# Dilated mixer: merge of the three groups' outputs spread over later steps, one half at a time

A Trainium2 kernel in Tile, reviewed for correctness before it was run.

## The reference

~~~python
import math
import jax
import jax.numpy as jnp
from jax import lax
import numpy as np
D_MODEL = 1024
BATCH = 1
SEQ = 1024
DEPTH = 2
N_MIXERS = 2
N_MLA_LAYERS = (DEPTH + 1) // 2
N_DIL_LAYERS = DEPTH // 2
MLA_HEADS = 16
MLA_NOPE = 64
MLA_ROPE = 32
MLA_QK = MLA_NOPE + MLA_ROPE
MLA_V = 64
Q_LORA = 3 * D_MODEL // 8
KV_LORA = D_MODEL // 4
MLA_IN = Q_LORA + KV_LORA + MLA_ROPE
ROPE_THETA = 10000.0
Q_BLOCK = 128
DIL_GROUPS = ((128, 1), (512, 4), (2048, 16))
N_DIL_GROUPS = len(DIL_GROUPS)
DIL_HEADS = 16
DIL_HEAD_DIM = 64
DIL_IN = N_DIL_GROUPS * 3 * DIL_HEADS * DIL_HEAD_DIM
N_BUCKETS = 32
MAX_DISTANCE = 1024
D_FF = 4 * D_MODEL
N_MOD = 6
EPS = 1e-6
kernel_name = "hybrid_mla_dilated_encoder"
def rms_norm(x, g):
    xf = x.astype(jnp.float32)
    y = xf * lax.rsqrt(jnp.mean(xf * xf, axis=-1, keepdims=True) + EPS)
    return (y * g.astype(jnp.float32)).astype(x.dtype)
def rope(x, pos):
    half = x.shape[-1] // 2
    inv = 1.0 / (ROPE_THETA ** (jnp.arange(half, dtype=jnp.float32) / half))
    ang = pos.astype(jnp.float32)[..., None] * inv
    ang = ang.reshape(ang.shape[:2] + (1,) * (x.ndim - 3) + (half,))
    cos, sin = jnp.cos(ang), jnp.sin(ang)
    x1 = x[..., :half].astype(jnp.float32)
    x2 = x[..., half:].astype(jnp.float32)
    out = jnp.concatenate([x1 * cos - x2 * sin, x2 * cos + x1 * sin], axis=-1)
    return out.astype(x.dtype)
def t5_bucket(rel):
    nb = N_BUCKETS // 2
    max_exact = nb // 2
    ret = jnp.where(rel > 0, nb, 0)
    n = jnp.abs(rel)
    nf = jnp.maximum(n, 1).astype(jnp.float32)
    large = max_exact + (jnp.log(nf / max_exact) / math.log(MAX_DISTANCE / max_exact)
                         * (nb - max_exact)).astype(jnp.int32)
    large = jnp.minimum(large, nb - 1)
    return ret + jnp.where(n < max_exact, n, large)
def dense_attention(q, k, v, scale):
    B, S, H, Dk = q.shape
    nq = S // Q_BLOCK
    qb = jnp.moveaxis(q.reshape(B, nq, Q_BLOCK, H, Dk), 1, 0)
    def block(qi):
        s = jnp.einsum('bqhd,bkhd->bhqk', qi, k, preferred_element_type=jnp.float32) * scale
        p = jax.nn.softmax(s, axis=-1).astype(v.dtype)
        return jnp.einsum('bhqk,bkhd->bqhd', p, v)
    o = lax.map(block, qb)
    return jnp.moveaxis(o, 0, 1).reshape(B, S, H, v.shape[-1])
def mla_mixer(h, pos, w_in, g_qa, w_qb, g_kva, w_kvb, g_q, g_k, w_o):
    B, S, _ = h.shape
    proj = h @ w_in
    q_lat = proj[..., :Q_LORA]
    kv_lat = proj[..., Q_LORA:Q_LORA + KV_LORA]
    k_rope = rope(proj[..., Q_LORA + KV_LORA:], pos)
    q = (rms_norm(q_lat, g_qa) @ w_qb).reshape(B, S, MLA_HEADS, MLA_QK)
    kv = (rms_norm(kv_lat, g_kva) @ w_kvb).reshape(B, S, MLA_HEADS, MLA_NOPE + MLA_V)
    q = jnp.concatenate([q[..., :MLA_NOPE], rope(q[..., MLA_NOPE:], pos)], axis=-1)
    k = jnp.concatenate([kv[..., :MLA_NOPE],
                         jnp.broadcast_to(k_rope[:, :, None, :], (B, S, MLA_HEADS, MLA_ROPE))],
                        axis=-1)
    v = kv[..., MLA_NOPE:]
    q = rms_norm(q, g_q)
    k = rms_norm(k, g_k)
    o = dense_attention(q, k, v, MLA_QK ** -0.5)
    return o.reshape(B, S, MLA_HEADS * MLA_V) @ w_o
def _to_residues(t, dilation):
    B, S = t.shape[:2]
    L = S // dilation
    t = t.reshape((B, L, dilation) + t.shape[2:])
    t = jnp.moveaxis(t, 2, 1)
    return t.reshape((B * dilation, L) + t.shape[3:])
def _from_residues(t, batch, dilation):
    L = t.shape[1]
    t = t.reshape((batch, dilation, L) + t.shape[2:])
    t = jnp.moveaxis(t, 1, 2)
    return t.reshape((batch, L * dilation) + t.shape[3:])
def dilated_group(q, k, v, pos, bias_table, window, dilation):
    B, S, H, Dh = q.shape
    half = window // (2 * dilation)
    blk = half
    L = S // dilation
    nb = -(-L // blk)
    Lp = nb * blk
    padq = Lp - L
    N = B * dilation
    qr, kr, vr, pr = (_to_residues(t, dilation) for t in (q, k, v, pos))
    qb = jnp.pad(qr, ((0, 0), (0, padq), (0, 0), (0, 0))).reshape(N, nb, blk, H, Dh)
    def key_blocks(t):
        pad = [(0, 0), (blk, padq + blk)] + [(0, 0)] * (t.ndim - 2)
        t = jnp.pad(t, pad).reshape((N, nb + 2, blk) + t.shape[2:])
        return jnp.concatenate([t[:, :-2], t[:, 1:-1], t[:, 2:]], axis=2)
    kb, vb, pk = key_blocks(kr), key_blocks(vr), key_blocks(pr)
    pq = jnp.pad(pr, ((0, 0), (0, padq))).reshape(N, nb, blk)
    qi = jnp.arange(nb)[:, None] * blk + jnp.arange(blk)[None, :]
    ki = jnp.arange(nb)[:, None] * blk - blk + jnp.arange(3 * blk)[None, :]
    valid = ((ki[:, None, :] >= 0) & (ki[:, None, :] < L)
             & (jnp.abs(qi[:, :, None] - ki[:, None, :]) <= half))
    bucket = t5_bucket(pk[:, :, None, :] - pq[:, :, :, None])
    bias = jnp.moveaxis(bias_table[bucket], -1, 2).astype(jnp.float32)
    s = jnp.einsum('nbqhd,nbkhd->nbhqk', qb, kb,
                   preferred_element_type=jnp.float32) * (DIL_HEAD_DIM ** -0.5) + bias
    s = jnp.where(valid[None, :, None], s, -jnp.inf)
    lse = jax.nn.logsumexp(s, axis=-1)
    p = jnp.exp(s - lse[..., None]).astype(v.dtype)
    o = jnp.einsum('nbhqk,nbkhd->nbqhd', p, vb).reshape(N, Lp, H, Dh)[:, :L]
    lse = jnp.moveaxis(lse, 2, 3).reshape(N, Lp, H)[:, :L]
    return _from_residues(o, B, dilation), _from_residues(lse, B, dilation)
def dilated_mixer(h, pos, w_in, g_q, g_k, rel_bias, w_o):
    B, S, _ = h.shape
    proj = (h @ w_in).reshape(B, S, N_DIL_GROUPS, 3, DIL_HEADS, DIL_HEAD_DIM)
    outs, lses = [], []
    for gi, (window, dilation) in enumerate(DIL_GROUPS):
        q = rms_norm(proj[:, :, gi, 0], g_q[gi])
        k = rms_norm(proj[:, :, gi, 1], g_k[gi])
        v = proj[:, :, gi, 2]
        table = rel_bias[:, gi * DIL_HEADS:(gi + 1) * DIL_HEADS]
        o, lse = dilated_group(q, k, v, pos, table, window, dilation)
        outs.append(o)
        lses.append(lse)
    o_all = jnp.stack(outs, axis=0)
    wts = jax.nn.softmax(jnp.stack(lses, axis=0), axis=0)
    o = jnp.einsum('gbsh,gbshd->bshd', wts.astype(o_all.dtype), o_all)
    return o.reshape(B, S, DIL_HEADS * DIL_HEAD_DIM) @ w_o
def setup_inputs(seed: int = 0) -> dict:
    key = jax.random.key(seed)
    ks = jax.random.split(key, 24)
    f32 = jnp.float32
    nrm = lambda k, shape, s: jax.random.normal(k, shape, f32) * s
    gain = lambda k, shape: 1.0 + 0.05 * jax.random.normal(k, shape, f32)
    D = D_MODEL
    return {
        "x": nrm(ks[0], (BATCH, SEQ, D), 1.0),
        "c": nrm(ks[1], (BATCH, D), 1.0),
        "positions": jnp.broadcast_to(jnp.arange(SEQ, dtype=jnp.int32), (BATCH, SEQ)),
        "ada_w": nrm(ks[2], (DEPTH, D, N_MOD * D), 0.5 * D ** -0.5),
        "ada_b": nrm(ks[3], (DEPTH, N_MOD * D), 0.02),
        "norm_mix": gain(ks[4], (DEPTH, D)),
        "norm_mlp": gain(ks[5], (DEPTH, D)),
        "mlp_w1": nrm(ks[6], (DEPTH, D, D_FF), D ** -0.5),
        "mlp_w2": nrm(ks[7], (DEPTH, D_FF, D), D_FF ** -0.5),
        "mla_w_in": nrm(ks[8], (N_MLA_LAYERS, D, MLA_IN), D ** -0.5),
        "mla_g_qa": gain(ks[9], (N_MLA_LAYERS, Q_LORA)),
        "mla_w_qb": nrm(ks[10], (N_MLA_LAYERS, Q_LORA, MLA_HEADS * MLA_QK), Q_LORA ** -0.5),
        "mla_g_kva": gain(ks[11], (N_MLA_LAYERS, KV_LORA)),
        "mla_w_kvb": nrm(ks[12], (N_MLA_LAYERS, KV_LORA, MLA_HEADS * (MLA_NOPE + MLA_V)), KV_LORA ** -0.5),
        "mla_g_q": gain(ks[13], (N_MLA_LAYERS, MLA_QK)),
        "mla_g_k": gain(ks[14], (N_MLA_LAYERS, MLA_QK)),
        "mla_w_o": nrm(ks[15], (N_MLA_LAYERS, MLA_HEADS * MLA_V, D), (MLA_HEADS * MLA_V) ** -0.5),
        "dil_w_in": nrm(ks[16], (N_DIL_LAYERS, D, DIL_IN), D ** -0.5),
        "dil_g_q": gain(ks[17], (N_DIL_LAYERS, N_DIL_GROUPS, DIL_HEAD_DIM)),
        "dil_g_k": gain(ks[18], (N_DIL_LAYERS, N_DIL_GROUPS, DIL_HEAD_DIM)),
        "dil_w_o": nrm(ks[19], (N_DIL_LAYERS, DIL_HEADS * DIL_HEAD_DIM, D), (DIL_HEADS * DIL_HEAD_DIM) ** -0.5),
        "rel_bias": nrm(ks[20], (N_BUCKETS, N_DIL_GROUPS * DIL_HEADS), 0.3),
    }
def reference(x, c, positions, ada_w, ada_b, norm_mix, norm_mlp, mlp_w1, mlp_w2,
              mla_w_in, mla_g_qa, mla_w_qb, mla_g_kva, mla_w_kvb, mla_g_q, mla_g_k, mla_w_o,
              dil_w_in, dil_g_q, dil_g_k, dil_w_o, rel_bias):
    B, S, D = x.shape
    cond = jax.nn.silu(c)
    for i in range(DEPTH):
        mod = (cond @ ada_w[i] + ada_b[i]).reshape(B, N_MOD, D)
        shift1, scale1, gate1 = mod[:, 0, None, :], mod[:, 1, None, :], mod[:, 2, None, :]
        shift2, scale2, gate2 = mod[:, 3, None, :], mod[:, 4, None, :], mod[:, 5, None, :]
        h = rms_norm(x, norm_mix[i]) * (1 + scale1) + shift1
        j = i // N_MIXERS
        if i % N_MIXERS == 0:
            y = mla_mixer(h, positions, mla_w_in[j], mla_g_qa[j], mla_w_qb[j], mla_g_kva[j],
                          mla_w_kvb[j], mla_g_q[j], mla_g_k[j], mla_w_o[j])
        else:
            y = dilated_mixer(h, positions, dil_w_in[j], dil_g_q[j], dil_g_k[j], rel_bias, dil_w_o[j])
        x = x + gate1 * y
        h = rms_norm(x, norm_mlp[i]) * (1 + scale2) + shift2
        x = x + gate2 * (jnp.square(jax.nn.relu(h @ mlp_w1[i])) @ mlp_w2[i])
    return x
_drawn_inputs = setup_inputs
def setup_inputs(seed=0):
    import zlib
    import numpy as np
    out = dict(_drawn_inputs(seed))
    spreads = {}
    factors = {'norm_mix': 8.0,
     'mla_g_qa': 8.0,
     'mla_w_qb': 2.748,
     'mla_g_kva': 8.0,
     'mla_g_q': 8.0,
     'mla_g_k': 8.0,
     'dil_g_q': 8.0,
     'dil_g_k': 8.0,
     'rel_bias': 5.849}
    for name, (base, spread) in spreads.items():
        noise = np.random.default_rng([zlib.crc32(name.encode()), seed]).standard_normal(out[name].shape)
        drawn = base * np.exp(spread * noise) if base else spread * noise
        out[name] = jnp.asarray(drawn.astype(out[name].dtype))
    for name, factor in factors.items():
        out[name] = (out[name] * factor).astype(out[name].dtype)
    return out
~~~

## The kernel before

This version passed the check below.

Parts that the change does not touch are left out, as marked.

~~~python
import math
from contextlib import ExitStack
from fractions import Fraction
import concourse.bass as bass
import concourse.tile as tile
from concourse import mybir
from concourse.masks import make_identity
F32 = mybir.dt.float32
F32R = mybir.dt.float32r
F16 = mybir.dt.float16
BF16 = mybir.dt.bfloat16
I32 = mybir.dt.int32
AF = mybir.ActivationFunctionType
ALU = mybir.AluOpType
AX = mybir.AxisListType
PSUM = bass.MemoryType.PSUM
DRAM = bass.MemoryType.DRAM
P = 128
D = 1024
S = 1024
NT = 8
ND = 8
EPS = 1e-6
H = 16
QL, KL, NR = 384, 256, 32
QK = 96
FF = 4096
NEG = -1.0e30
ROPE_INV = [1.0, 0.5623413324356079, 0.3162277638912201, 0.17782793939113617, 0.10000000149011612,
# ... lines 30 to 32 left out
TURN = "0.15915494309189533576888376337251436203445964574045644874766734405889679763422653509011380276625308595607"
SIN = [6.283185307179272, -41.34170223990397, 81.60524914911338, -76.70584755192637, 42.058135154406145,
       -15.081487582176214, 3.6658800799569424]
class K:
    def __init__(self, ctx, tc, a, ng=29):
        self.ctx, self.tc, self.nc, self.a = ctx, tc, tc.nc, a
        nc = tc.nc
        self.cp = ctx.enter_context(tc.tile_pool(name="const", bufs=1))
        self.gp = ctx.enter_context(tc.tile_pool(name="gran", bufs=ng))
        self.tp = ctx.enter_context(tc.tile_pool(name="tmp", bufs=4))
        self.sp = ctx.enter_context(tc.tile_pool(name="small", bufs=4))
        nc.vector.memset(self.sp.tile([P, 32], F32, tag="pad", bufs=1, name="pad"), 0.0)
        self.dp = ctx.enter_context(tc.tile_pool(name="scratch", bufs=1, space=DRAM))
# ... lines 46 to 48 left out
    def aux(self, n):
        self.ax = ExitStack()
        self.ap = self.ax.enter_context(self.tc.tile_pool(name=self.nm("aux"), bufs=n, reuse_waits="tile"))
    def aux_end(self):
        self.ax.close()
    def X(self, name, shape=(P, 1024), dt=F32R):
        return self.ap.tile(list(shape), dt, tag="x", name=self.nm(name))
    def Z(self, name, shape=(P, 1024), dt=F32R):
        return (self.zp or self.ap).tile(list(shape), dt, tag="x", name=self.nm(name))
# ... lines 58 to 60 left out
    def G(self, name, shape=(P, 1024), dt=F32R):
        return self.gp.tile(list(shape), dt, tag="g", name=self.nm(name))
    def T(self, name, shape=(P, 512), dt=F32, tag="t2"):
        return self.tp.tile(list(shape), dt, tag=tag, name=self.nm(name))
    def sm(self, name, n, dt=F32, bufs=6):
        return self.sp.tile([P, n], dt, tag=f"s{n}", bufs=bufs, name=self.nm(name))
    def C(self, name, shape, dt=F32):
        return self.cp.tile(list(shape), dt, tag=name, name=name)
    def M(self, name, shape, dt=F32):
        return self.mp.tile(list(shape), dt, tag=name, name=name)
    def setup(self):
# ... lines 72 to 78 left out
        self.gates = self.dp.tile([4, 1024], F32, name="gates")
        self.onerow = self.dp.tile([1, S], F32, name="onerow")
# ... lines 81 to 125 left out
    def consts(self, psp):
        nc = self.nc
        ps = psp.tile([P, 512], F32, tag="b1", name=self.nm("psc"))
# ... lines 129 to 145 left out
    def ada_cols2(self, l, c, acc, psp, tag):
        ps = psp.tile([P, 512], F32, tag=tag, name=self.nm("psac"))
# ... lines 148 to 153 left out
    def pin_from(self, mark, engine=None):
        bb = self.nc.cur_bb.bb.instructions
        last = {}
        for n, i in enumerate(bb):
            prev, last[i.engine] = last.get(i.engine), i
            if n >= mark and prev is not None and engine in (None, i.engine):
                self.tc.add_manual_dep(i, prev.name, mybir.DependencyInfo(
# ... lines 161 to 177 left out
    def ada_end(self, l, s, acc, row, psp, tag):
        nc = self.nc
        PS = lambda: psp.tile([P, 512], F32, tag=tag, bufs={"m": 8, "t": 3}.get(tag), name=self.nm("psac"))
# ... lines 181 to 250 left out
    def xT(self, xh, d, psp, tag):
        ps = psp.tile([P, 512], F32, tag=tag, bufs={"h": 2, "m": 8}.get(tag), name=self.nm("pst"))
# ... lines 253 to 279 left out
    def h_steps(self, xs, mods, alloc=None, halloc=None, pin=False, act=False, keep=None):
        Hh, at = self.h_at()
        xh = []
        steps = [lambda psp, tag: xh.extend(self.xhat(xs, alloc, pin, act))]
        for d in range(ND):
            steps.append(lambda psp, tag, d=d: self.h_store(Hh, d, self.xT(xh, d, psp, tag), mods(), act=act or pin and d % 2 == 0,
                                                            alloc=halloc, keep=keep))
        return at, steps
    def h_forms(self, xs0, xs1, mods, xalloc):
# ... lines 289 to 294 left out
        def form(name, src, pin=False):
            g = [self.G("hf", (P, 2, 512)) for _ in range(2)]
            nc.scalar.activation(g[0], src, AF.Copy)
            lo = nc.vector.tensor_tensor(g[1], src, g[0].bitcast(F32), op=ALU.subtract)
# ... lines 299 to 361 left out
    def rope_tables(self):
# ... lines 363 to 365 left out
        N = 128
# ... lines 367 to 416 left out
    def rope(self, eng, out, x, cos, sin, n, name):
        u, w, u2, w2 = (self.mp.tile([P, n, 16], F32, tag=f"rp{n}", bufs=4, name=self.nm(name + k))
# ... lines 419 to 437 left out
    def mla(self, xs, ada0, xs1, mods, tail):
        nc, a, tc = self.nc, self.a, self.tc
        LT = [[[], []], [[], []]]
# ... lines 441 to 444 left out
        gq = self.M("gq", [QK, 1])
        def heads_load(hf, i):
            if i < 3:
                return self.load(a["mla_w_qb"][0, i * P : (i + 1) * P, hf * 768 : (hf + 1) * 768], (P, 768), "wqr")
            return self.load(a["mla_w_kvb"][0, (i - 3) * P : (i - 2) * P, hf * 1024 : (hf + 1) * 1024], (P, 1024), "wkvr")
        def heads_split(i, raw):
            n, alloc = (768, 768, 768, 1024, 1024)[i], self.X if i < 4 else self.G
# ... lines 452 to 456 left out
        with tc.tile_pool(name="psA", bufs=2, space=PSUM, reuse_waits="tile") as psp:
# ... lines 458 to 467 left out
            B1 = lambda name: psp.tile([P, 512], F32, tag="b1", name=self.nm(name))
            Q = lambda name: psp.tile([P, 512], F32, tag="q", bufs=4, name=self.nm(name))
            def psums(t):
                if t % 2 == 0:
                    psums.kv = psp.tile([P, 2, 256], F32, tag="kv", name=self.nm("psin"))
# ... lines 473 to 586 left out
        qkv = self.dp.tile([H, S, 256], F32, name="qkv")
        hw = [w0, []]
        heads, maxes = {}, {}
        md, ld, rd = (self.dp.tile([H, S], F32, name=x) for x in ("mrow", "lrow", "rrow"))
# ... lines 591 to 593 left out
        def prep(h, part, pt):
            hd = heads[h]
            if part == 0:
# ... lines 597 to 599 left out
                hd["v"] = self.mp.tile([P, 1040], F32R, tag="hv", bufs=3, name=self.nm("hv"))
# ... lines 601 to 636 left out
        with tc.tile_pool(name="psB", bufs=8, space=PSUM, reuse_waits="tile") as psp:
            B = lambda name: psp.tile([P, 512], F32, tag="b", name=self.nm(name))
            raw = None
            for hf in range(2):
                w = hw[hf]
                for t in range(NT):
                    ts = slice(t * P, (t + 1) * P)
# ... lines 644 to 677 left out
                    for b in range(2):
                        qr = st[b][:, :, 64:96]
                        self.rope(nc.gpsimd, qr, qr, *(self.cs[k][:, t : t + 1, :].broadcast_to([P, 4, 16])
                                                       for k in ("cos", "sin")), 4, "qr")
                        h0 = hf * 8 + b * 4
                        nc.sync.dma_start(out=qkv[h0 : h0 + 4, ts, :].rearrange("h t e -> t h e"), in_=st[b])
                    if hf == 0:
                        if t == 0:
                            latents(2, lats[2], 2, B("pslt"))
# ... lines 687 to 703 left out
        O = [[[None] * 4 for _ in range(2)] for _ in range(2)]
        oTd = self.dp.tile([4, 2, P, 2, 512], F32, name="moTd")
        OT = {}
        with tc.tile_pool(name="psC", bufs=2, space=PSUM, reuse_waits="tile") as psp:
            PT = lambda name: psp.tile([P, 512], F32, tag="t", bufs=3, name=self.nm(name))
            ps_av, ps_p = {}, {}
            def scores(n):
                h, kt = divmod(n, 8)
                hd = heads[h]
                ps = [psp.tile([P, 512], F32, tag="s", bufs=3, name=self.nm("pss")) for _ in range(2)]
# ... lines 714 to 731 left out
            def av(n):
                h, kt = divmod(n, 8)
                if kt == 0:
                    ps_av[h] = [psp.tile([P, 512], F32, tag="av", name=self.nm("pav")) for _ in range(2)]
# ... lines 736 to 791 left out
            N = 8 * H
# ... lines 793 to 850 left out
    def proj_res(self, O, order, wo, gate, xs, mods, xalloc, done, more, first=None):
        nc = self.nc
        with self.tc.tile_pool(name="psO", bufs=2 if first else 6, space=PSUM, reuse_waits="tile") as psp:
# ... lines 854 to 865 left out
            def Y():
                n = Y.n = Y.n + 1
                return (first if first and n % 6 < 4 else psp).tile([P, 512], F32, tag="y", name=self.nm("psy"))
# ... lines 869 to 910 left out
    def mlp7(self, l, early, R, steps, xd, out, more=(), nxt=None, keep=None):
        nc, a = self.nc, self.a
        NP = FF // 256
        tt = lambda o, x, y, op=ALU.add: nc.vector.tensor_tensor(o, x, y, op=op)
        uf = self.dp.tile([7, NP, P, 512], F32, name=f"uf{l}")
        UF = {n: i for i, n in enumerate(("L11", "S1", "L12", "L22", "S3", "S2", "S4"))}
        prod = [("L11", "R11"), ("L12", "R21"), ("S4", "R22"), ("L22", "T4"), ("S1", "T1"), ("S2", "T2"), ("S3", "T3")]
        order, order2 = ([prod[i - 1] for i in o] for o in ((1, 6, 2, 7, 5, 4, 3), (1, 6, 5, 2, 3, 7, 4)))
        with self.tc.tile_pool(name="psM", bufs=8, space=PSUM, reuse_waits="tile") as psp:
            M = lambda: psp.tile([P, 512], F32, tag="m", name=self.nm("psm"))
# ... lines 921 to 926 left out
            def w_sums(L, q):
                S = [self.X("ws", (P, 2, 4, P), F32) for _ in range(2)]
# ... lines 929 to 984 left out
            def d_form(i, g, ld):
# ... lines 986 to 988 left out
                def split(x):
                    r.extend(self.X("d" + k, (P, 2, 512)) for k in "hl")
                    self.split(*r[-2:], x)
                split(u)
# ... lines 993 to 1014 left out
            E = len(Ls)
# ... lines 1016 to 1021 left out
            N = len(seq)
# ... lines 1023 to 1142 left out
    def bias_check(self, psp):
        nc, a = self.nc, self.a
        self.HS = P * 257
        self.bias = [self.dp.tile([9, H, self.HS], F32, name=f"bias{g}") for g in range(3)]
# ... lines 1147 to 1154 left out
        ps = psp.tile([P, 512], F32, tag="b1", name=self.nm("pse"))
# ... lines 1156 to 1159 left out
        ps = psp.tile([P, 512], F32, tag="b1", name=self.nm("psp"))
# ... lines 1161 to 1170 left out
    def bias_setup(self, bp, pos):
        nc, a = self.nc, self.a
        nc.sync.dma_start(out=pos, in_=a["positions"].broadcast_to([pos.partition_size(), S]))
        bnd = bp.tile([P, 2], F32, tag="bnd", name=self.nm("bnd"))
        nc.sync.dma_start(out=bnd, in_=a["bounds"][:, 0:2])
        tab = bp.tile([P, 48], F32, tag="tab", name=self.nm("tab"))
# ... lines 1177 to 1179 left out
        for k in range(3):
            tb = bp.tile([P, 48], BF16, tag=f"tab{k}", name=self.nm("tabp"))
# ... lines 1182 to 1192 left out
    def bias_even(self, bp, psp, tag):
# ... lines 1194 to 1218 left out
        for g in range(3):
            ps = psp.tile([P, 512], F32, tag=tag, bufs=8, name=self.nm("psb"))
# ... lines 1221 to 1223 left out
            V = bp.tile([P, 257], F32, tag=f"bv{g}", name=self.nm("bv"))
# ... lines 1225 to 1227 left out
            f2 = self.bias[g][8] if g < 2 else self.dp.tile([H, self.HS], F32, name="f2")
# ... lines 1229 to 1241 left out
    def bias_any(self):
        nc, a, tc = self.nc, self.a, self.tc
        with tc.If(self.even == 0):
            with tc.tile_pool(name="gen", bufs=2) as gp, tc.tile_pool(name="gen1", bufs=1) as g1, \
                    tc.tile_pool(name="genp", bufs=3, space=PSUM) as psp:
                pos, bnd, parts = self.bias_setup(g1, g1.tile([P, S], I32, name="gpos"))
                msk = g1.tile([P, 2, 256], F32, name="msk")
                nc.sync.dma_start(out=msk, in_=a["bounds"][:, 2:514].rearrange("p (a b) -> p a b", a=2))
                for g, dil in enumerate((1, 4, 16)):
                    PAD = 256
                    pk = g1.tile([P, PAD + S + 512], I32, name=f"pk{g}", tag="pk")
# ... lines 1253 to 1257 left out
                    for k in range(3):
                        dm = g1.tile([P, H, 4], BF16, name=f"dm{g}{k}", tag=f"dm{k}")
# ... lines 1260 to 1264 left out
                    for t in range(NT):
# ... lines 1266 to 1275 left out
                        for j0 in range(64, 192, 32) if g == 2 else range(0, 256, 32):
                            dl = gp.tile([P, 8, P], I32, name=self.nm("gd"), tag="gd")
# ... lines 1278 to 1287 left out
                            fd = gp.tile([P, 8, P], F32, name=self.nm("gf"), tag="gf")
                            ft = gp.tile([P, 8, P], F32, name=self.nm("gt"), tag="gt")
                            X = gp.tile([P, 8, P], BF16, name=self.nm("gx"), tag="gx")
                            self.onehot(bnd, X, dl, fd, ft)
                            ps = psp.tile([P, 8, H, 4], F32, tag="b1", name=self.nm("psg"))
# ... lines 1293 to 1296 left out
                            bt = gp.tile([P, H, 8, 4], F32, name=self.nm("gb"), tag="gb")
# ... lines 1298 to 1337 left out
    def dil_v(self, xs, mods, at0, keep, w11, f11, vd):
# ... lines 1339 to 1343 left out
        hd = self.dp.tile([2, P, 2, 512], F32, name="h21")
        h0 = at0.tiles
        L = {f"L1{j + 1}": [[h0[k][2 * j + p] for k in range(2)] for p in range(2)] for j in range(2)}
        W = {(0, "11"): w11}
        F = {0: f11}
        V = {}
# ... lines 1350 to 1398 left out
        A, S = {}, {}
# ... lines 1400 to 1429 left out
        with self.tc.tile_pool(name="psV", bufs=8, space=PSUM, reuse_waits="tile") as psp:
# ... lines 1431 to 1435 left out
            for n, (g, i) in enumerate(seq):
# ... lines 1437 to 1460 left out
                ps = [psp.tile([P, 512], F32, tag="m", name=self.nm("psv")) for _ in range(4)]
# ... lines 1462 to 1488 left out
    def dil(self, at0, at1, tail, wqk, vd):
        nc, a, tc = self.nc, self.a, self.tc
        ctx = ExitStack()
        mkp = lambda name, bufs: ctx.enter_context(tc.tile_pool(name=name, bufs=bufs, reuse_waits="tile"))
        dpool = mkp("dil", 2)
        banks = ExitStack()
        psp = [banks.enter_context(tc.tile_pool(name="psD", bufs=8, space=PSUM, reuse_waits="tile"))]
        D_ = lambda name, shape, dt, bufs: dpool.tile(list(shape), dt, tag=name, bufs=bufs, name=self.nm(name))
        PS = lambda name, dt=F32: psp[0].tile([P, 512], dt, tag="b", name=self.nm(name))
        gain = dpool.tile([P, 3, 64], F32, name="dgain", bufs=1)
# ... lines 1499 to 1502 left out
        stat = dpool.tile([P, 3, 8, 2, H], F32, name="stat", bufs=1)
        Ud = self.dp.tile([8, S, 2, P], F32, name="U")
        oTd = self.dp.tile([6, 2, P, 2, 512], F32, name="oTd")
        Sd = [self.dp.tile([S, 2 * H], F32, name=f"S{g}") for g in range(2)]
        ln14 = dpool.tile([P, 1], F32, name="ln14", bufs=1)
# ... lines 1508 to 1589 left out
            w0 = window(u["g"], t)
            q = u["q"].pop(t)
            for n, (a, b) in enumerate(((0, 0), (1, 0), (0, 1))):
                for e in range(2):
                    r = slice(64 * e, 64 * e + 64)
                    nc.tensor.matmul(pss[e][:, i * 256 : (i + 1) * 256], q[r, a, :], u["k"][r, b, w0 : w0 + 256],
                                     start=n == 0, stop=n == 2)
        def scores(u, t, pss, i):
            g, pr = u["g"], u["pr"]
            bt = D_("bt", (P, 2, 256), F32, 3)
            idx = self.even * (8 - t) + t
            src = self.bias[g][bass.ds(idx, 1), 2 * pr : 2 * pr + 2, 0 : P * 256]
            b0, b1 = (64, 192) if g == 2 else (0, 256)
            nc.sync.dma_start(out=bt[:, :, b0:b1], in_=src.rearrange("o h (q c) -> q (o h) c", c=256)[:, :, b0:b1])
            off = window(g, t) - (P * t - 64)
            lo, hi = span(g, t)
            p = D_("pd", (P, 2, 256), F32, 3)
            for e in range(2):
                nc.vector.tensor_tensor_reduce(
                    p[:, e, lo:hi], pss[e][:, i * 256 + lo - off : i * 256 + hi - off], bt[:, e, lo:hi], op0=ALU.add, op1=ALU.max,
                    scale=1.0, scalar=-3.0e38, accum_out=stat[:, g, t, 0, 2 * pr + e : 2 * pr + e + 1])
            nb = self.sm("dnb", 2)
            nc.scalar.activation(nb, stat[:, g, t, 0, 2 * pr : 2 * pr + 2], AF.Identity, scale=-1.0, bias=ln14)
            for e in range(2):
                nc.scalar.activation(p[:, e, lo:hi], p[:, e, lo:hi], AF.Exp, bias=nb[:, e : e + 1],
                                     accum_out=stat[:, g, t, 1, 2 * pr + e : 2 * pr + e + 1])
            if g < 2:
                if lo:
                    nc.gpsimd.memset(p[:, :, 0:lo], 0)
                if hi < 256:
                    nc.gpsimd.memset(p[:, :, hi:256], 0)
            return p[:, :, b0:b1]
        def attend(pairs, pe):
            pss = [PS("pss") for _ in range(2)]
            for i, (u, t) in enumerate(pairs):
                products(u, t, pss, i)
            n = len(pairs)
            g = pairs[0][0]["g"]
            m = 4 * P * (1 if g == 2 else 2)
            flat = lambda x: x.rearrange("p i c -> p (i c)")[:, 0 : n * m]
            parts = lambda x: flat(x).rearrange("p (i k c) -> p i k c", i=n, k=2)
            if pe:
                pT = D_("pT", (P, 2, 8 * P), F16, 2)
                ps = PS("pspt")
                for i, (u, t) in enumerate(pairs):
                    p = scores(u, t, pss, i)
                    for e in range(2):
                        nc.tensor.transpose(ps[:, (2 * i + e) * P : (2 * i + e + 1) * P], p[:, e], self.ident)
                x = ps[:, 0 : n * 2 * P].rearrange("p (i c) -> p i c", i=n)
                nc.scalar.activation(parts(pT)[:, :, 0], x, AF.Copy)
                nc.vector.tensor_tensor(parts(pT)[:, :, 1], x, parts(pT)[:, :, 0], op=ALU.subtract)
            else:
                ph, pT = (D_(x, (P, 2, 8 * P), F16, 2) for x in ("ph", "pT"))
                for i, (u, t) in enumerate(pairs):
                    p = scores(u, t, pss, i)
                    hi, lo = (parts(ph)[:, i, k].rearrange("p (h c) -> p h c", h=2) for k in range(2))
                    nc.scalar.activation(hi, p, AF.Copy)
                    (nc.gpsimd if i or g == 2 else nc.vector).tensor_tensor(lo, p, hi, op=ALU.subtract)
                nc.sync.dma_start_transpose(out=flat(pT).rearrange("p (b q) -> p b q", q=P), in_=flat(ph))
            return [(u, t, parts(pT)[:, i]) for i, (u, t) in enumerate(pairs)]
        def av(u, t, pT):
            g, pr = u["g"], u["pr"]
            n = 1 if g == 2 else 2
            ps = PS("psav")
            for e in range(2):
                for b in range(n):
                    v = u["V"][t + b][:, (2 * pr + e) % 4, :]
                    o = ps[:, e * 192 : (e + 1) * 192]
                    c = slice((n * e + b) * P, (n * e + b + 1) * P)
                    nc.tensor.matmul(o, pT[:, 0, c], v, start=b == 0, stop=False)
                    nc.tensor.matmul(o[:, 0:128], pT[:, 1, c], v[:, 0:128], start=False, stop=b == n - 1)
            nc.vector.tensor_reduce(u["U"][:, t, :].rearrange("p (e d) -> p e d", e=2),
                                    ps[:, 0:384].rearrange("p (e k d) -> p e d k", e=2, k=3), op=ALU.add, axis=AX.X)
            if t == 7:
                finish(u)
            elif t == 3 and (g, pr) == (2, 7):
                last(u, 0)
        O = [[[None] * 4 for _ in range(2)] for _ in range(2)]
        merged = []
        def finish(u):
            g, pr = u["g"], u["pr"]
            U = u["U"]
            if g < 2:
                dst = Ud[pr, :, g, :]
                if g == 0:
                    nc.sync.dma_start(out=dst.rearrange("(t p) e -> p t e", p=P), in_=U)
                else:
                    v = dst.rearrange("(l p r) e -> p r l e", r=4, p=P)
                    for l in range(2):
                        nc.sync.dma_start(out=v[:, :, l, :], in_=U[:, l::2, :])
                if pr == 7:
                    sv = stat[:, g].rearrange("p t k h -> p t (k h)")
                    if g == 0:
                        nc.sync.dma_start(out=Sd[g].rearrange("(t p) e -> p t e", p=P), in_=sv)
                    else:
                        v = Sd[g].rearrange("(l p r) e -> p r l e", r=4, p=P)
                        for l in range(2):
                            nc.sync.dma_start(out=v[:, :, l, :], in_=sv[:, l::2, :])
                return
            if pr == 0:
                for k in range(2):
                    v = Sd[k].rearrange("(l t r) e -> r l t e", t=8, r=2)
                    for i in range(2):
                        nc.sync.dma_start(out=stat[64 * i : 64 * i + 64, k].rearrange("p t k h -> p t (k h)"), in_=v[i])
            if pr < 7:
                f = factors(pr, 0, 8)
                for hf in range(2):
                    merge(u, hf, f[:, :, 4 * hf : 4 * hf + 4])
                merged.append((u, u["at"], (0, 1)))
            else:
                last(u, 1)
        def factors(pr, t0, n):
            hs = slice(2 * pr, 2 * pr + 2)
            v = lambda x: x.rearrange("p (t h) -> p t h", h=2)
            v3 = lambda x: x.rearrange("p (g t h) -> p g t h", g=3, h=2)
            b3 = lambda x: v(x).unsqueeze(1).broadcast_to([P, 3, n, 2])
            m, l = (stat[:, :, t0 : t0 + n, k, hs] for k in range(2))
            M, den = (self.sm(x, 16)[:, 0 : 2 * n] for x in ("mgm", "mgd"))
            f, w = (self.sm(x, 48, bufs=4)[:, 0 : 6 * n] for x in ("mgf", "mgw"))
            nc.vector.tensor_reduce(v(M), m.rearrange("p g t h -> p t h g"), op=ALU.max, axis=AX.X)
            nc.vector.tensor_tensor(v3(f), m, b3(M), op=ALU.subtract)
            nc.scalar.activation(f, f, AF.Exp)
            nc.vector.tensor_tensor(v3(w), v3(f), l, op=ALU.mult)
            nc.vector.tensor_reduce(v(den), v3(w).rearrange("p g t h -> p t h g"), op=ALU.add, axis=AX.X)
            nc.vector.reciprocal(den, den)
            nc.vector.tensor_tensor(v3(f), v3(f), b3(den), op=ALU.mult)
            return v3(f)
        def merge(u, hf, f):
            U = u["U"][:, 4 * hf : 4 * hf + 4, :]
            x = u["um"][hf]
            heads = lambda y: y.rearrange("p t (h e) -> p t h e", h=2)
            for k, y in ((2, U), (1, x[:, :, 1]), (0, x[:, :, 0])):
                y4 = heads(y)
                nc.vector.tensor_tensor(y4, y4, f[:, k].unsqueeze(3).broadcast_to([P, 4, 2, 64]), op=ALU.mult)
                if k < 2:
                    nc.vector.tensor_tensor(U, U, y, op=ALU.add)
        def last(u, hf):
            merge(u, hf, factors(u["pr"], 4 * hf, 4))
            merged.append((u, u["at"], (hf,)))
        def emit(u, ths):
            pr = u["pr"]
            if pr == 6:
                for k in range(2):
                    for th in range(2):
                        O[k][th][3] = self.G(f"oT{k}", (P, 2, 512))
            for th in ths:
                ps = PS("psot")
                for i in range(4):
                    nc.tensor.transpose(ps[:, i * P : (i + 1) * P], u["U"][:, 4 * th + i, :], self.ident)
                if pr >= 6:
                    self.split(O[0][th][3][:, pr - 6, :], O[1][th][3][:, pr - 6, :], ps)
                else:
                    s_ = self.G("oT", (P, 2, 512))
                    self.split(s_[:, 0, :], s_[:, 1, :], ps)
                    nc.scalar.dma_start(out=oTd[pr, th], in_=s_.bitcast(F32))
        def um(u, hfs):
            u.setdefault("um", [])
            v = Ud[u["pr"]].rearrange("(l t r) k e -> r l t (k e)", t=8, r=2)
            for hf in hfs:
                x = self.G("um", (P, 4, 2, P), F32)
                for i in range(2):
                    nc.scalar.dma_start(out=x[64 * i : 64 * i + 64].rearrange("p t k e -> p t (k e)"), in_=v[i][:, 4 * hf : 4 * hf + 4, :])
                u["um"].append(x)
        steps = []
        for g in range(3):
            steps += [("qk", g, pr, tp) for pr in range(8) for tp in range(4)] + [None] * (1 if g < 2 else 6)
        loads, wts = {}, {}
        mark = len(nc.cur_bb.bb.instructions)
        end = max(n for n, x in enumerate(steps) if x is not None)
        firsts = {n: s for n, s in enumerate(steps) if s is not None and s[3] == 0}
        def fetch(n):
            if n in firsts:
                loads[n] = self.dil_weights(*firsts[n][1:3], eng=nc.scalar)
        def fetch_split(n):
            if n in firsts:
                wts[firsts[n][0:3]] = loads.pop(n)()
        vtodo, VSs = {}, {}
        for n, (_, g, pr, _) in firsts.items():
            if pr % 2 == 0:
                VS = VSs[(g, pr // 2)] = {}
                VS["load"] = lambda g=g, c=pr // 2, VS=VS: VS.update(raws=v_load(g, c))
                vtodo.setdefault(n - 4, []).append(VS["load"])
                for t in range(0, 9 if g < 2 else 8, 2):
                    vtodo.setdefault(n - 2 + t // 2, []).append(lambda t=t, VS=VS: v_parts(VS["raws"], VS, t))
                vtodo.setdefault(n - 2 + t // 2, []).append(lambda VS=VS: VS.pop("raws"))
        h = [at0, at1]
        HT = [at0.tiles, at1.tiles]
        new = None
        def permute(g, dp, k):
            for th in range(2):
                x = self.G("hTp", (P, 2, 512))
                new[th][k].append(x)
                for oh in range(2):
                    src = HT[oh][k][dp].bitcast(F32)
                    if g == 1:
                        i_ = src.rearrange("p d (l r) -> p d r l", r=4)[:, :, 2 * th : 2 * th + 2, :]
                        copies = [(x.rearrange("p d (r b l) -> p d r b l", r=2, b=2)[:, :, :, oh, :], i_)]
                    else:
                        i_ = src.rearrange("p d (b l a) -> p d a b l", b=2, a=4)
                        o_ = x.rearrange("p d (a b l) -> p d a b l", a=2, b=4)
                        copies = [(o_[:, :, q, 2 * oh : 2 * oh + 2, :], i_[:, :, 2 * th + q]) for q in range(2)]
                    for o_, i_ in copies:
                        e = permute.n % 5
                        permute.n += 1
                        if e in (0, 2):
                            nc.scalar.activation(o_, i_, AF.Copy)
                        elif e in (1, 3):
                            nc.vector.tensor_copy(o_, i_)
                        else:
                            nc.gpsimd.tensor_scalar(o_, i_, 1.0, 1.0, op0=ALU.mult, op1=ALU.mult)
        permute.n = 0
        perms = []
        units = {}
        transposed, scored, ready, carry, stacking, stk, late = [], [], [], [], None, [], []
        src = lambda pp, i, th: oTd[2 * pp : 2 * pp + 2, th, :, i, :].rearrange("r p f -> p r f")
        wts[("qk", 0, 0)] = wqk
        for n in sorted(vtodo):
            if n < 0:
                for f in vtodo.pop(n):
                    f()
        for n, step in enumerate(steps):
            fetch(n + 2)
            for f in vtodo.pop(n, ()):
                f()
            if step is None and perms:
                while perms:
                    permute(*perms.pop(0))
                HT = new
                h = [(lambda k, d, t=t: t[k][d // 2][:, d % 2, :]) for t in HT]
            if step is not None and n + 1 < len(steps) and steps[n + 1] is None and step[1] < 2:
                new = [[[], []], [[], []]]
                perms = [(step[1] + 1, dp, k) for dp in range(4) for k in range(2)]
                for _ in range(2):
                    permute(*perms.pop(0))
            w = None
            if step is not None:
                kind, g, pr, tp = step
                w = wts[(kind, g, pr)]
                if tp == 0:
                    units[(g, pr)] = {"g": g, "pr": pr, "q": {}, "V": VSs[(g, pr // 2)],
                                      "k": D_("kT", (P, 2, S + 512), F32R, 2), "U": self.G("U", (P, 8, P), F32)}
                u = units[(g, pr)]
            fetch_split(n + 1)
            transposed, scored = scored, attend(ready, n > end) if ready else []
            for u_, t_, _ in scored:
                if u_["g"] == 2:
                    if u_["pr"] < 7:
                        if t_ == 7:
                            um(u_, (0, 1))
                    elif t_ in (1, 5):
                        um(u_, (t_ // 4,))
            if step is not None:
                ps = PS("psproj")
                project(h, w, ps, 0, 2 * tp)
            ready, carry = carry, []
            stk.append(stacking)
            if len(stk) > 1:
                x = stk.pop(0)
                if x is not None:
                    stacks(*x)
                    u_, tp_ = x[:2]
                    if u_["g"] == 2:
                        ready = ready + [(u_, 2 * tp_), (u_, 2 * tp_ + 1)]
                    else:
                        ready = ready + ([(u_, 2 * tp_ - 1), (u_, 2 * tp_)] if tp_ else [(u_, 0)])
                        carry = [(u_, 7)] if tp_ == 3 else []
            if step is not None:
                project(h, w, ps, 1, 2 * tp + 1)
                if step[1:3] == (2, 7):
                    tail(tp)
            late, merged[:] = late + merged, []
            while late and (step is None or late[0][1] < n):
                u_, _, ths = late.pop(0)
                emit(u_, ths)
            for x in transposed:
                x[0]["at"] = n
                av(*x)
            stacking = None
            if step is not None:
                stacking = (u, tp, qkstep(u, tp, ps))
                if n == end:
                    self.pin_from(mark, mybir.EngineType.PE)
                    banks.close()
                    first = banks.enter_context(tc.tile_pool(name="psY", bufs=4, space=PSUM, reuse_waits="tile"))
                    psp[0] = ctx.enter_context(tc.tile_pool(name="psT", bufs=4, space=PSUM, reuse_waits="tile"))
                    for pp in range(3):
                        self.reload(O, src, pp, 0, nc.sync)
        ctx.close()
        for pp in range(3):
            self.reload(O, src, pp, 1, nc.sync)
        return O, first, banks
def program(tc, a):
    nc = tc.nc
    with ExitStack() as ctx:
        k = K(ctx, tc, a)
        k.setup()
        xrow = lambda t: a["x"][0, t * P : (t + 1) * P, :]
        with tc.tile_pool(name="ps0", bufs=2, space=PSUM, reuse_waits="tile") as psp:
            k.const_loads()
            xs0 = [k.load(xrow(t), (P, 1024), "x", pin=True) for t in range(4)]
            ada0 = k.ada_load2(0, 0, k.G)
            k.conditioning()
            k.bias_check(psp)
            k.bias_even_load()
        k.bias_any()
        k.aux(16)
        mctx = ExitStack()
        k.mp = mctx.enter_context(tc.tile_pool(name="mla", bufs=1))
        k.ada_start([(0, s) for s in (2, 4, 3)])
        mods = lambda l, s: (lambda: (k.mods[(l, s)], k.mods[(l, s + 1)]))
        xs1 = lambda: [k.load(xrow(t), (P, 1024), "x", alloc=k.X, pin=True) for t in range(4, 8)]
        xs, wo = [], {0: [], 1: []}
        tail, raws = {}, {}
        at = lambda n, f: tail.setdefault(n, []).append(f)
        for i in range(4):
            at(113 + 2 * i, lambda i=i: raws.update({i: k.wo_raw(a["mla_w_o"][0], 0, i)}))
            at(117 + 2 * i, lambda i=i: wo[0].append(k.wo_form(raws.pop(i))))
        at(119, lambda: xs.extend(k.load(xrow(t), (P, 1024), "x", alloc=k.X) for t in range(4)))
        O, oTd = k.mla(xs0, ada0, xs1, mods(0, 0), tail)
        mctx.close()
        zctx = ExitStack()
        k.zp = zctx.enter_context(tc.tile_pool(name="ada", bufs=3, reuse_waits="tile"))
        gate = k.gate(0, 0)
        src = lambda pp, i, th: oTd[2 * pp : 2 * pp + 2, i, :, th, :].rearrange("r p f -> p r f")
        for pp in range(2):
            k.reload(O, src, pp, 0)
        wo[1] = [k.wo_load(a["mla_w_o"][0], 1, dp) for dp in range(4)]
        xs += [k.load(xrow(t), (P, 1024), "x", alloc=k.X) for t in range(4, 8)]
        for pp in range(2):
            k.reload(O, src, pp, 1)
        xm = [k.dp.tile([S, D], F32, name=f"xm{l}") for l in range(2)]
# ... lines 1921 to 1930 left out
        xd = k.dp.tile([S, D], F32, name="xd")
        k.ada_start([(0, 5)] + [(1, s) for s in (1, 0)])
        with tc.tile_pool(name="bias", bufs=1) as bp:
# ... lines 1934 to 1940 left out
            def bias_step(psp, tag):
                if not bias:
                    bias.append(k.bias_even(bp, psp, tag))
                writes.extend(next(bias[0]) or ())
            for n in (8, 13):
                fill[n].append(bias_step)
# ... lines 1947 to 1958 left out
        vd = k.dp.tile([3, S, D], F32, name="v")
# ... lines 1960 to 1964 left out
        def tail(tp):
# ... lines 1966 to 1969 left out
            if tp == 3:
                got["gate"] = k.gate(1, 0)
                wo[0].extend(k.wo_load(a["dil_w_o"][0], 0, dp) for dp in range(2, 4))
        O, first, banks = k.dil(at, at1, tail, wqk, vd)
        k.aux(20)
# ... lines 1975 to 1989 left out
_INS = ["x", "c", "positions", "ada_w", "ada_b", "norm_mix", "norm_mlp", "mlp_w1", "mlp_w2", "mla_w_in", "mla_g_qa",
# ... lines 1991 to 2008 left out
def kernel(**inputs):
# ... lines 2010 to 2014 left out
    for name in _INS + ["bounds"]:
        v = np.ascontiguousarray(inputs[name]) if name != "bounds" else shape_constants()
        arrays[f"in_{name}"] = v
        aps[name] = nc.dram_tensor(f"in_{name}", v.shape, mybir.dt.from_np(v.dtype), kind="ExternalInput").ap()
    out = nc.dram_tensor("out_0", (1, S, D), F32, kind="ExternalOutput").ap()
# ... lines 2020 to 2025 left out
~~~

## The change

When a head pair of the third group finishes, its softmax-weighted merge with the other two groups no longer runs as one burst inside `finish`. The pair's two halves go into a `merging` list. The step loop takes one half per step ahead of the projections, computes its factors for four tiles, merges it and passes it on for transposition. The aim is to smooth Vector engine work across steps while the arithmetic stays the same.

~~~diff
--- before.py
+++ after.py
@@ -1664,9 +1664,9 @@
                 finish(u)
             elif t == 3 and (g, pr) == (2, 7):
                 last(u, 0)
         O = [[[None] * 4 for _ in range(2)] for _ in range(2)]
-        merged = []
+        merged, merging = [], []
         def finish(u):
             g, pr = u["g"], u["pr"]
             U = u["U"]
             if g < 2:
@@ -1691,12 +1691,9 @@
                     v = Sd[k].rearrange("(l t r) e -> r l t e", t=8, r=2)
                     for i in range(2):
                         nc.sync.dma_start(out=stat[64 * i : 64 * i + 64, k].rearrange("p t k h -> p t (k h)"), in_=v[i])
             if pr < 7:
-                f = factors(pr, 0, 8)
-                for hf in range(2):
-                    merge(u, hf, f[:, :, 4 * hf : 4 * hf + 4])
-                merged.append((u, u["at"], (0, 1)))
+                merging.extend((u, hf) for hf in range(2))
             else:
                 last(u, 1)
         def factors(pr, t0, n):
             hs = slice(2 * pr, 2 * pr + 2)
@@ -1837,8 +1834,12 @@
                         if t_ == 7:
                             um(u_, (0, 1))
                     elif t_ in (1, 5):
                         um(u_, (t_ // 4,))
+            if merging:
+                u_, hf = merging.pop(0)
+                merge(u_, hf, factors(u_["pr"], 4 * hf, 4))
+                merged.append((u_, n, (hf,)))
             if step is not None:
                 ps = PS("psproj")
                 project(h, w, ps, 0, 2 * tp)
             ready, carry = carry, []
~~~

## The check

The check is the build for the chip, then a run in the instruction-level simulator with its race detector on. The run must end, and the outputs must be finite and agree with the reference within bounds. The ways it can end:

A. it passes
B. a data race: two accesses to the same memory (SBUF, PSUM or DRAM) that nothing orders, a PSUM bank conflict among them
C. a semaphore race: a wait that different increments can meet, or an increment or clear that is not ordered with a wait and can change what the wait sees
D. deadlock or hang: instructions wait on each other for ever, whether the build finds the cycle, the simulator stops, or the run times out
E. NaN or inf turns up in an output or on the way
F. wrong values: finite, but they differ from the reference by more than the check allows
G. a read of memory that was never written or still holds another tile's data, or an access out of bounds
H. the build refuses the kernel: no space, an operand or instruction that the hardware rules do not allow, or a check of the builder such as low-precision accumulation
I. the chip stops the program with an error

## The review, before the run

**Schedule.** Group 2 occupies steps 66 to 97, with pair `pr` and `tp` at 66+4pr+tp, so `end` is 97. Steps 98 to 103 are `None`. Work from step m is stacked at m+2, scored at m+3 and passed to `av` at m+4. `finish` for pair `pr` therefore runs at 73+4pr: 73 for pair 0 and 97 for pair 6.

Before the change, each of pairs 0 to 6 produced one `merged` entry, `(u, u["at"], (0, 1))`, and so one `emit` call. Now each produces two entries and two `emit` calls, one with `(0,)` and one with `(1,)`.

**Place of least trust: `emit` for pair 6.** It opens with `if pr == 6:` and sets all four `O[k][th][3] = self.G(f"oT{k}", (P, 2, 512))` regardless of `ths`. That was correct when pair 6 was emitted once.
- Step 98: `merging.pop(0)` yields (pair 6, 0). The step is `None`, so `emit` follows at once. It creates tiles A for every k and th, and writes `[:, 0, :]` of the th=0 tiles for both k.
- Step 99: (pair 6, 1) is popped and emitted. The same branch runs again and replaces all four list entries with new tiles B. Only the th=1 tiles of B get `[:, 0, :]`.
- Step 100 onwards: pair 7 is emitted through `last` and writes `[:, 1, :]` of B for both th.

`O[0][0][3][:, 0, :]` and `O[1][0][3][:, 0, :]` now name bytes of B that nothing writes. Pair 6's first half sits in A tiles that are no longer referenced. The later reloads use `for pp in range(3)`, so they never fill index 3.

The output projection takes `O` and contracts over all four double blocks, so it reads those halves. The `gran` slots have been recycled many times, so the bytes still belong to an earlier tile. aside, the simulator refuses such a read.

**Pair 7 ordering.** `last(u, 0)` is reached at the end of step 99, after pair 6's second emit, so pair 7 writes only into B. Nothing restores the lost half.

**Pairs 0 to 5.** `emit` allocates a fresh `s_` per th and stores it to `oTd[pr, th]`, so splitting the call is harmless. Pair 5 finishes at 93 and its halves are emitted at 95 and 96. That precedes the th=0 reload at step 97.

**Factors.** `factors(pr, 4 * hf, 4)` reduces over groups separately for each tile and head, so two calls of four match one call of eight. `last` already used this form, and the shapes match `merge`.

**Statistics.** At pair 0, the DMAs that permute `stat` for groups 0 and 1 are traced in `finish` at step 73. The first deferred `factors` comes at step 74, so tracked dependencies order them.

**`um` and `U` lifetimes.** `um` tiles are loaded at 72+4pr and consumed at 74+4pr and 75+4pr. Each unit has its own list, so `u["um"][hf]` is right. `U` now lives until the emit at 76+4pr, overlapping the next pair's `U`.

This adds one or two live granules out of 29. The weight helper's slot use is not shown, so a small risk of a slot deadlock remains.

**PSUM, semaphores, races.** The bank pools are unchanged, and `psot` is written by transposes and read by `split` as before. All ordering is generated from tile accesses. PE pinning at step 97 keeps trace order, and the delayed merges precede their transposes in that order.

**Queue drain.** `merging` holds at most two entries, with four steps between finishes. Pair 6's entries leave at 98 and 99, so none remain at step 103.

Chances: A 2%, B 1%, C 0%, D 4%, E 4%, F 3%, G 83%, H 3%, I 0%.

Forecast: G

## The result

The version read memory that it had not written, or went out of bounds.

~~~text
RuntimeError: Attempt to read data for sbuf tensor oT0_6623_34542 (id: 4898) accessed memory that's potentially conflicting with
  - hTp_5732_29776 (line 62, 
~~~

## The repair

A later version passed the same check. Against the failing version:

~~~diff
--- before.py
+++ after.py
@@ -1719,19 +1719,19 @@
                 y4 = heads(y)
                 nc.vector.tensor_tensor(y4, y4, f[:, k].unsqueeze(3).broadcast_to([P, 4, 2, 64]), op=ALU.mult)
                 if k < 2:
                     nc.vector.tensor_tensor(U, U, y, op=ALU.add)
         def last(u, hf):
             merge(u, hf, factors(u["pr"], 4 * hf, 4))
             merged.append((u, u["at"], (hf,)))
         def emit(u, ths):
             pr = u["pr"]
-            if pr == 6:
+            if pr == 6 and 0 in ths:
                 for k in range(2):
                     for th in range(2):
                         O[k][th][3] = self.G(f"oT{k}", (P, 2, 512))
             for th in ths:
                 ps = PS("psot")
                 for i in range(4):
                     nc.tensor.transpose(ps[:, i * P : (i + 1) * P], u["U"][:, 4 * th + i, :], self.ident)
                 if pr >= 6:
                     self.split(O[0][th][3][:, pr - 6, :], O[1][th][3][:, pr - 6, :], ps)
~~~

## Why

The fault lies between the call count of `emit` and its branch `if pr == 6:`. That branch puts four new tiles into `O[k][th][3]` with `self.G(f"oT{k}", (P, 2, 512))`, whatever `ths` says. Before the change, `finish` appended `(u, u["at"], (0, 1))` once for pair 6, so the branch ran once and both halves went into the same four tiles. The change appends `(u_, n, (hf,))` from the step loop, once per half, so pair 6 reaches `emit` twice.

Group 2 fills steps 66 to 97, and its pair `pr` finishes in step 73 + 4·pr, so pair 6 finishes in step 97. The events follow in code order.
- Step 98 is a `None` step. It pops half 0, merges it and emits it at once. Four tiles are created, and `self.split` writes `[:, 0, :]` of the two tiles with th = 0.
- Step 99 pops and emits half 1. The branch replaces all four entries, and only the two new tiles with th = 1 get `[:, 0, :]`. The step-98 data is in tiles that `O` no longer names.
- Later in step 99, `av` reaches t = 3 of pair 7 and calls `last(u, 0)`. Its emit in step 100 writes `[:, 1, :]` of the new th = 0 tiles. The other half of pair 7 is emitted in step 102.

The first half of the new `O[0][0][3]` and `O[1][0][3]` is therefore never written. A tile gets its slot at its first write, which here is pair 7's write of the other half. The unwritten half still holds the bytes of the slot's previous tile.

The message fits. It names a tile `oT0`, the name given to `O[0][...][3]`, and a conflict with `hTp`. Both come from `G` and share the tag `"g"` of the pool `gran`; line 62 in the message is the `return` line of `G`. The `hTp` tiles are the permuted inputs, last needed by group 2's projections, so their slots are free by then. No reload fills index 3, since the loops over `self.reload` in `dil` run `for pp in range(3)` and `oTd` holds only pairs 0 to 5.

The repair is one condition, `if pr == 6 and 0 in ths:`. `merging` is popped from the front and `late` keeps its order, so half 0 of pair 6 is always emitted first. It creates the four tiles, and half 1 now writes into the same ones. All four tiles then receive `[:, 0, :]` from pair 6 and `[:, 1, :]` from pair 7. This cures the fault: the lost data reaches the tiles that `O` names, and the repaired version passed the comparison of values as well.

The queue `merging`, the split of `factors` into two calls of four tiles and the earlier place of `merge` in the step are unchanged by the repair. They are not at fault in themselves.

The evidence does not show which instruction made the refused read. It is most likely in the output projection, most of whose body is left out. Nor does it say which of the several tiles named `oT0` the number 6623 denotes; the trace above points to the second one with th = 0.

## On a chip

By the code, yes: the chip would take whatever bytes the slot held, for the tile in the message those of an old `hTp` tile, as pair 6's merged output for half of the tokens, and the output would be wrong with nothing in the code to notice it. No chip run is shown and no skill page treats this case, so this rests on the code alone.

## The review in hindsight

The review named the cause, the tiles and the letter. The deciding step was to set the new number of `emit` calls against the body of `emit`: "Now each produces two entries and two `emit` calls". It then asked what the function does besides looping over `ths`, and found the branch that creates tiles for every k and th.

Counting steps 98, 99 and 100 settled which tiles were left half written and showed that pair 7 wrote only into the second set. The observation that the reloads use `for pp in range(3)` closed a way in which index 3 might have been filled from elsewhere.

It also rightly expected stale bytes by noting that the `gran` slots had been used many times; the message names such an earlier tile. The claim that the projection reads all four double blocks was an inference about lines left out, and the refused read of an `oT0` tile is in keeping with it.

## What to carry to other kernels

When a change splits one call into several calls over parts, read the callee for work done once per call, above all tile allocation, that sits outside the loop over the parts. For every tile kept in a list, count the writes that reach the object the list names at the end, half by half. A second allocation under the same list entry drops the list's reference to the first one's data, and a partly written tile leaves the rest of its slot to the previous tile, or unwritten if there was none.
